# A change to a kernel

A Trainium2 kernel in raw Bass. Each change is traced through the code before it is run; then its result is given, and at the end why.

## The inputs

From the reference program:

~~~python
D_MODEL = 1024
BATCH = 1
SEQ = 1024
DEPTH = 1
DEC_BATCH = 8
DEC_SEQ = 16
PAST_LEN = 512
CHUNK = 64
N_META = 16
HEAD_DIM = 64
FOX_HEADS = 8
SWA_HEADS = 8
SWA_KV_HEADS = 2
WINDOW = 128
WINDOW_CHUNKS = WINDOW // CHUNK
SWA_BUF = min(WINDOW, PAST_LEN)
D_FF = 4 * D_MODEL
ROPE_THETA = 10000.0
Q_BLOCK = 128
EPS = 1e-6
FORGET_BIAS_INIT = 3.0
FOX_W = FOX_HEADS * HEAD_DIM
SWA_QW = SWA_HEADS * HEAD_DIM
SWA_KVW = SWA_KV_HEADS * HEAD_DIM
IN_SIZES = (FOX_W, FOX_W, FOX_W, FOX_HEADS, SWA_QW, SWA_KVW, SWA_KVW, D_MODEL, D_MODEL)
D_IN = sum(IN_SIZES)
kernel_name = "fox_swa_sink_meta_streaming_encoder_step"
_drawn_inputs = setup_inputs
def setup_inputs(seed: int = 0) -> dict:
    key = jax.random.key(seed)
    ks = jax.random.split(key, 20)
    nrm = lambda k, shape, scale: jax.random.normal(k, shape, jnp.float32) * scale
    return {
        'x_prompt': nrm(ks[0], (BATCH, SEQ, D_MODEL), 1.0),
        'x_sample': nrm(ks[1], (DEC_BATCH, DEC_SEQ, D_MODEL), 1.0),
        'cache_fox_k': nrm(ks[2], (DEPTH, DEC_BATCH, PAST_LEN, FOX_HEADS, HEAD_DIM), 1.0),
        'cache_fox_v': nrm(ks[3], (DEPTH, DEC_BATCH, PAST_LEN, FOX_HEADS, HEAD_DIM), 1.0),
        'cache_fox_logf': jax.nn.log_sigmoid(FORGET_BIAS_INIT + nrm(ks[4], (DEPTH, DEC_BATCH, PAST_LEN, FOX_HEADS), 1.0)),
        'cache_swa_k': nrm(ks[5], (DEPTH, DEC_BATCH, SWA_BUF, SWA_KV_HEADS, HEAD_DIM), 1.0),
        'cache_swa_v': nrm(ks[6], (DEPTH, DEC_BATCH, SWA_BUF, SWA_KV_HEADS, HEAD_DIM), 1.0),
        'meta_tokens': nrm(ks[7], (N_META, D_MODEL), 1.0),
        'w_in': nrm(ks[8], (DEPTH, D_MODEL, D_IN), D_MODEL ** -0.5),
        'b_forget': FORGET_BIAS_INIT + nrm(ks[9], (DEPTH, FOX_HEADS), 0.1),
        'attn_sinks': nrm(ks[10], (DEPTH, SWA_HEADS), 0.5),
        'w_o_fox': nrm(ks[11], (DEPTH, FOX_W, D_MODEL), FOX_W ** -0.5),
        'w_o_swa': nrm(ks[12], (DEPTH, SWA_QW, D_MODEL), SWA_QW ** -0.5),
        'w_out': nrm(ks[13], (DEPTH, D_MODEL, D_MODEL), D_MODEL ** -0.5),
        'g_pre_mix': 1.0 + nrm(ks[14], (DEPTH, D_MODEL), 0.05),
        'g_post_mix': 1.0 + nrm(ks[15], (DEPTH, D_MODEL), 0.05),
        'g_pre_mlp': 1.0 + nrm(ks[16], (DEPTH, D_MODEL), 0.05),
        'g_post_mlp': 1.0 + nrm(ks[17], (DEPTH, D_MODEL), 0.05),
        'w_up': nrm(ks[18], (DEPTH, D_MODEL, D_FF), D_MODEL ** -0.5),
        'w_down': nrm(ks[19], (DEPTH, D_FF, D_MODEL), D_FF ** -0.5),
    }
def setup_inputs(seed=0):
    import zlib
    import numpy as np
    out = dict(_drawn_inputs(seed))
    spreads = {}
    factors = {'attn_sinks': 8.0}
    for name, (base, spread) in spreads.items():
        noise = np.random.default_rng([zlib.crc32(name.encode()), seed]).standard_normal(out[name].shape)
        drawn = base * np.exp(spread * noise) if base else spread * noise
        out[name] = __import__('jax').numpy.asarray(drawn.astype(out[name].dtype))
    for name, factor in factors.items():
        out[name] = (out[name] * factor).astype(out[name].dtype)
    return out
~~~

## The kernel

This version passes the check below. Parts that the changes do not touch are left out, as marked.

~~~python
from contextlib import ExitStack
import concourse.bass as bass
from concourse import mybir
P = 128
F32 = mybir.dt.float32
F32R = mybir.dt.float32r
ALU = mybir.AluOpType
ACT = mybir.ActivationFunctionType
AX_X = mybir.AxisListType.X
D = 1024
KT = D // P
META, SEQ, STREAMS, NEW = 16, 1024, 8, 16
PAST, SBUF_WIN = 512, 128
SAMPLE = STREAMS * NEW
TOK = SEQ + SAMPLE
NT = META + TOK
KEYS = META + SEQ
S0 = KEYS
HEADS, DH = 8, 64
# ... lines 20 to 22 left out
SCALE = DH ** -0.5
# ... lines 24 to 30 left out
CHUNK_TOK = [(META + 384 * c, META + 384 * c + 384) for c in range(3)]
TT = TOK // P
GRP = 4
# ... lines 34 to 43 stand in the diff
GROUPS = ITEMS // 2
# ... lines 45 to 59 stand in the diff
    w = fox_w(i)
    n = -(-w // 512)
    step = -(-w // (16 * n)) * 16
# ... lines 63 to 72 stand in the diff
        out.append([(units[m // 3], m % 3) for m in range(done // 8, (done + n) // 8)])
        done += n
    assert done == 24 * len(units)
    return out
FOX_ENDS, SWA_ENDS = ends(FOX_FILL, FOX_FILL_UNITS), ends(SWA_FILL, SWA_FILL_UNITS)
FOX_CH = [sum(len(fox_chunks(m % 8)) for m in range(n)) for n in range(ITEMS + 1)]
SWA_CB = FOX_CH[ITEMS]
SAM_CB = SWA_CB + ITEMS
NORM_R = 20
TURN, V_ROUND, K_ROUND, HI = {}, {}, {}, {}
def number_rounds():
    r, hi = NORM_R, 0
    for s in range(STEPS):
        p, t = divmod(s, 16)
        if 0 <= s - 2 < ITEMS:
            TURN[s - 2] = []
            for _ in four_by_four((s - 2) % 8 + 2):
                TURN[s - 2].append(r)
# ... lines 91 to 93 left out
        if p < 4 and t in (2, 3):
            for _ in range(2 if t == 2 else 1):
                V_ROUND.setdefault(p, []).append(r)
# ... lines 97 to 103 stand in the diff
SWA_PRE, HI_PRE = number_rounds()
SWA_RB = SWA_PRE + 4
HI_SWA = HI_PRE + 7
SAM_RB = SWA_RB + ITEMS
assert SAM_RB % 2 == 0 and SAM_CB % 2 == 0 and SWA_PRE % 2 == 0
class Unit:
    def __init__(self, b, per=0, it=0):
        self.n = b + per * it if per else b
        self.slot = b % 2
        self.nth = b // 2 + (per // 2) * it if per else b // 2
def layer(nc, I, O, scratch):
    o_scr, sig_scr, h_scr = scratch
    keep = ExitStack()
    with keep:
        def sb(name, shape, dt=F32, ctx=keep):
            return ctx.enter_context(nc.sbuf_tensor(name, shape, dt))
        def sem(name):
            return keep.enter_context(nc.semaphore(name))
        gb = [keep.enter_context(nc.psum_tensor(f"gb{c}", [P, 512], F32)) for c in range(3)]
        sc = [keep.enter_context(nc.psum_tensor(f"sc{c}", [P, 512], F32)) for c in range(2)]
        tp = [keep.enter_context(nc.psum_tensor(f"tp{c}", [P, 512], F32)) for c in range(2)]
# ... lines 125 to 130 left out
        ident = sb("ident", [P, P])
        ident_r = sb("ident_r", [P, P], F32R)
        mask_r = sb("mask_r", [P, P], F32R)
        osT_rl = sb("osT_rl", [P, 3 * 384])
# ... lines 135 to 143 stand in the diff
        cst = sb("cst", [P, T_ALL], ctx=A)
        Xh = sb("Xh", [P, KT * NT], F32R, A)
# ... lines 146 to 151 left out
        qTs = sb("qTs", [P, 4 * P], ctx=A)
        kTs = sb("kTs", [P, 4 * P], ctx=A)
        vTs = sb("vTs", [P, 4 * P], ctx=A)
# ... lines 155 to 157 left out
        ckb = [sb(f"ckb{h}", [P, KEYS], ctx=F1) for h in range(2)]
# ... lines 159 to 164 left out
        qbs = sb("qbs", [P, 4 * P], ctx=A2k)
        lfT = sb("lfT", [P, 80], ctx=A2k)
        A2 = ExitStack()
        nA = [None, sb("nA1", [P, NT], ctx=A2)]
        kk = [sb(f"kk{s}", [P, KEYS], F32R, A2) for s in range(2)]
        qs = [sb(f"qs{s}", [P, 1024], F32R, A2) for s in range(2)]
        A0 = ExitStack()
        lz, le, lw_, ll, ld = (sb(f"lf{c}", [8, NT], ctx=A0) for c in range(5))
        lone, cum_lf = sb("lone", [8, KEYS], ctx=A0), sb("cum_lf", [8, KEYS], ctx=A0)
        A0.close()
# ... lines 175 to 180 stand in the diff
        nB = sb("nB", [P, NT], ctx=A2)
        nC = sb("nC", [P, NT], ctx=A2)
        oT = osT_rl[:, 0:SEQ]
        sh = u[0][:, 512:912]
        A2.close()
        A3 = ExitStack()
# ... lines 187 to 192 left out
        KwT = sb("KwT", [P, P], ctx=A3)
        kvn = sb("kvn", [P, 10 * NEW], ctx=A3)
        vn = sb("vn", [NEW, 5 * P], ctx=A3)
        Ps = sb("Ps", [P, 5 * P], ctx=A3)
        Pw = sb("Pw", [P, 272], ctx=A3)
        PTs = sb("PTs", [P, 8 * P], ctx=A3)
# ... lines 199 to 205 stand in the diff
        A3.close()
        A2k.close()
# ... lines 208 to 250 left out
        bank_free = [sem(f"bank_free{c}") for c in range(3)]
        tp_full = sem("tp_full")
        tp_free = [sem(f"tp_free{s}") for s in range(2)]
        tp_hi = sem("tp_hi")
        sc_full, sc_free = sem("sc_full"), sem("sc_free")
        cst_in, cst_r, id_in, gpre_in = sem("cst_in"), sem("cst_r"), sem("id_in"), sem("gpre_in")
        x_in = [sem(f"x_in{t}") for t in range(10)]
        g_in, ssq_done, rstd_done, x_chain = sem("g_in"), sem("ssq_done"), sem("rstd_done"), sem("x_chain")
        sq_done, xs_done, x_hi, x_lo = sem("sq_done"), sem("xs_done"), sem("x_hi"), sem("x_lo")
        lf_chain, lf_act, lf_done, cum_out = sem("lf_chain"), sem("lf_act"), sem("lf_done"), sem("cum_out")
        ckb_in = [sem(f"ckb_in{h}") for h in range(2)]
        zero_s, one_set, tail_zero = sem("zero_s"), sem("one_set"), sem("tail_zero")
# ... lines 263 to 272 stand in the diff
        c_in = [sem(f"c_in{e}") for e in range(2)]
        sam_free, s_stage, s_cs, s_red = sem("sam_free"), sem("s_stage"), sem("s_cs"), sem("s_red")
        s_exp, s_sum, s_scl = sem("s_exp"), sem("s_sum"), sem("s_scl")
        sg_in = [sem(f"sg_in{e}") for e in range(2)]
        o_hi, o_lo, m_sum, m_hi, m_lo = sem("o_hi"), sem("o_lo"), sem("m_sum"), sem("m_hi"), sem("m_lo")
        wo_hi, wo_lo = sem("wo_hi"), [sem(f"wo_lo{e}") for e in range(2)]
        g2_in, g3_in, rv_done = sem("g2_in"), sem("g3_in"), sem("rv_done")
        xr_in = [sem(f"xr_in{e}") for e in range(2)]
        dn_full, dn_free = sem("dn_full"), sem("dn_free")
        hT_full, hT_free, h_hi = sem("hT_full"), [sem(f"hT_free{e}") for e in range(2)], sem("h_hi")
        h_done, hn_done, sq_a, sq_b = sem("h_done"), sem("hn_done"), sem("sq_a"), sem("sq_b")
        h_out = [sem(f"h_out{e}") for e in range(2)]
# ... lines 285 to 296 left out
        def load(sp, U, parts):
            if not isinstance(U.n, int) or U.n >= 2:
                sp.wait_ge(w_lo, U.n - 1)
            dst = raw[U.slot][:, :].rearrange("p (k n) -> p k n", k=KT)
# ... lines 301 to 311 left out
        def gemm(pe, U, c, cols, between=()):
# ... lines 313 to 333 left out
        def four(bank):
            return bank[:, :].rearrange("p (j n) -> p j n", j=4)
        XROWS = [META] + [P] * 9
        XCOL = [0] + [META + P * t for t in range(9)]
        XSRC = [I["meta_tokens"]] + [I["x_prompt"][0, P * t:P * t + P, :] for t in range(8)] + [
            I["x_sample"].rearrange("b l d -> (b l) d")]
        def norm_sp(sp):
            sp.dma_start(ident[:, :], I["cst"][:, C_ID:C_ID + P]).then_inc(id_in, 16)
            for t in range(10):
                sp.dma_start(xt[t][0:XROWS[t], :], XSRC[t]).then_inc(x_in[t], 16)
                if t == FIRST - 1:
# ... lines 345 to 351 stand in the diff
            sp.dma_start(bf, I["b_forget"].rearrange("o h -> h o")).then_inc(g_in, 16)
            for h in range(HEADS):
                row = (h % 4) * 32 + (h // 4) * 16
                sp.dma_start(sinkrow[row:row + 16, :], I["attn_sinks"][:, h:h + 1].to_broadcast([16, 1])).then_inc(g_in, 16)
        FIRST = 4
        def norm_act(act):
            def square(t):
# ... lines 359 to 361 left out
                nc.scalar.activation(junk[0:XROWS[t], :], xt[t][0:XROWS[t], :], ACT.Square,
                                     accum_out=ssq[0:XROWS[t], t:t + 1]).then_inc(ssq_done, 1)
# ... lines 364 to 397 left out
        def norm_dve(v):
# ... lines 399 to 401 left out
            for t in range(11):
                if t in (0, FIRST):
                    a, b, at_ = (0, FIRST, 1) if t == 0 else (FIRST, 10, 6)
                    v.wait_ge(ssq_done, b)
                    nc.vector.tensor_scalar(var[:, a:b], ssq[:, a:b], 1.0 / D, EPS, ALU.mult, ALU.add).then_inc(x_chain, 1)
                    v.wait_ge(x_chain, at_ + 1)
                    nc.vector.reciprocal(rv[:, a:b], var[:, a:b]).then_inc(rstd_done, 1)
                    rsqrt_dve(v, (a, b), at_ + 1, sq_done, 1 if t == 0 else 2)
                    v.wait_ge(gpre_in, 16)
                if t < 10:
                    n = XROWS[t]
                    nc.vector.scalar_tensor_tensor(xt[t][0:n, :], xt[t][0:n, :], rstd[0:n, t:t + 1], gpre[0:n, :],
                                                   ALU.mult, ALU.mult).then_inc(xs_done, 1)
                if t >= 1:
                    s, n, c0 = t - 1, XROWS[t - 1], XCOL[t - 1]
                    for h in range(2):
                        v.wait_ge(x_hi, 2 * s + h + 1)
# ... lines 419 to 427 stand in the diff
                n = XROWS[t]
                pe.wait_ge(xs_done, t + 1)
                for h in range(2):
                    if t:
                        pe.wait_ge(tp_free[h], t)
# ... lines 433 to 435 left out
                    last.then_inc(tp_full, 1)
# ... lines 437 to 442 left out
        class Count:
            def __init__(self, b, per=0, it=0):
                self.slot = b % 2
                self.n = b + per * it if per else b
                self.half = b // 2 + (per // 2) * it if per else b // 2
        def later(base, d):
            return Count(base[0] + d, base[1], base[2])
        def positive(x):
            return not isinstance(x, int) or x > 0
        def round_fill(pe, R, blocks, n=P, m=P):
            if positive(R.half):
                pe.wait_ge(tp_free[R.slot], R.half)
            for j, src in enumerate(blocks):
                last = nc.tensor.transpose(four(tp[R.slot])[0:n, j, 0:m], src, ident[0:m, 0:m])
            last.then_inc(tp_full, 1)
# ... lines 458 to 468 left out
        def part(t, reg, size, c0=0):
            if isinstance(reg, int):
                return t[:, c0 + reg * size:c0 + reg * size + size]
            return t[:, bass.ds(reg * size + c0, size)]
# ... lines 473 to 551 left out
        def unit_kept(eng, m):
            for c in range(3):
                eng.wait_ge(bank_free[c], m + 1)
        def q_keep(act, m, c, p):
            a, b = CHUNK_ALL[c]
            if c == 0 and p >= 2:
# ... lines 558 to 564 stand in the diff
                v.wait_ge(k_kept, p)
                v.wait_ge(k_hi, 2 * p)
                v.wait_ge(tp_full, K_ROUND[p - 1][-1] + 1)
            gemm_wait(v, Unit(m), c)
            nc.vector.tensor_copy(nB[:, a:b], gb[c][:, 0:b - a]).then_inc(bank_free[c], 1)
        def v_keep(v, m, c, p):
            a, b = CHUNK_ALL[c]
            if c == 0 and p >= 1:
                v.wait_ge(v_kept, p)
                v.wait_ge(tp_full, V_ROUND[p - 1][-1] + 1)
            gemm_wait(v, Unit(m), c)
            nc.vector.tensor_copy(nC[:, a:b], gb[c][:, 0:b - a]).then_inc(bank_free[c], 1)
# ... lines 577 to 583 left out
        def gate_act(act, U, c, g):
# ... lines 585 to 587 left out
            nc.scalar.activation(sig[:, 384 * c:384 * c + 384], gb[c][:, 0:384], ACT.Tanh,
                                 scale=0.5).then_inc(bank_free[c], 1)
        def gate_store(sp, U, g):
# ... lines 591 to 594 left out
            dst = sig_scr[g * P:g * P + P, :] if isinstance(g, int) else sig_scr[bass.ds(g * P, P), :]
            sp.dma_start(dst, sig[:, :]).then_inc(sig_out, 16)
        sh = u[0][:, 512:912]
        def rope_act(act, U, c, m, scale):
            a, b = CHUNK_ALL[c]
            gemm_wait(act, U, c)
            if positive(m):
                act.wait_ge(rope_b, m)
            for h in range(4):
                o = h ^ 1
                nc.scalar.activation(sh[32 * h:32 * h + 32, 0:b - a], gb[c][32 * o:32 * o + 32, 0:b - a],
                                     ACT.Copy, scale=scale).then_inc(rope_sh, 1)
        def rope_dve(v, U, c, m, scale, dst):
            a, b = CHUNK_ALL[c]
            v.wait_ge(rope_sh, m * 4 + 4)
            nc.vector.scalar_tensor_tensor(dst[:, a:b], gb[c][:, 0:b - a], scale, nB[:, a:b],
                                           ALU.mult, ALU.mult).then_inc(bank_free[c], 1)
# ... lines 612 to 626 left out
        def q_split_dve(v, M):
            p, h, c0 = M // 4, M % 4 // 2, META + 512 * (M % 2)
            hp = slice(DH * h, DH * h + DH)
            v.wait_ge(q_hi, 2 * M + 2)
            for x in (0, DH):
                nc.vector.tensor_tensor(qs[M % 2][x:x + DH, 512:1024], nA[p % 2][hp, c0:c0 + 512],
                                        qs[M % 2][hp, 0:512].bitcast(F32), ALU.subtract).then_inc(q_lo, 1)
# ... lines 634 to 639 left out
        def k_split_dve(v, H):
            hp = slice(DH * (H % 2), DH * (H % 2) + DH)
            lp = slice(DH - DH * (H % 2), P - DH * (H % 2))
            v.wait_ge(k_hi, H + 1)
            nc.vector.tensor_tensor(kk[H % 2][lp, :], nB[hp, 0:KEYS], kk[H % 2][hp, :].bitcast(F32),
                                    ALU.subtract).then_inc(k_lo, 1)
# ... lines 646 to 652 left out
        def fox_scores_pe(pe, n):
            H, i = fox_at(n)
# ... lines 655 to 660 left out
            for j, (a, b) in enumerate(fox_chunks(i)):
                C = Count(FOX_CH[n] + j)
                bank = chunk_slot(pe, C)
# ... lines 664 to 669 left out
        def fox_max_dve(v, n):
            H, i = fox_at(n)
            us, ms, parts = u[n % 2], 3 * (n % 4), fox_chunks(i)
            if n >= 2:
                v.wait_ge(tp_full, TURN[n - 2][-1] + 1)
            if i == 0:
                v.wait_ge(ckb_in[H % 2], 16 * (H // 2) + 16)
# ... lines 677 to 699 stand in the diff
                pool.wait_ge(tp_full, TURN[n - 2][-1] + 1)
# ... lines 701 to 710 stand in the diff
            if n == 0 and j == 0:
                act.wait_ge(cum_out, 16)
            if n % 2 == 0 and j == 0 and n >= 2:
                act.wait_ge(pv_done, n // 2)
            R = Count(TURN[n][j])
            act.wait_ge(tp_full, R.n + 1)
            nc.scalar.activation(PTh3[:, a:b, x:x + P], four(tp[R.slot])[:, 0:b - a, :], ACT.Copy).then_inc(tp_hi, 1)
# ... lines 718 to 724 left out
        def fox_values_pe(pe, G):
            H, e = G // 4, G % 4
# ... lines 727 to 743 left out
        def fox_out_dve(v, G):
            H, e = G // 4, G % 4
            o = 2 * P * (G % 2)
            if e == 0 and H >= 2:
                v.wait_ge(o_out[H % 2], 16 * (H // 2))
            v.wait_ge(o_half, G + 1)
            nc.vector.tensor_tensor(oT[DH * (H % 2):DH * (H % 2) + DH, 2 * P * e:2 * P * e + 2 * P], po[0:DH, o:o + 2 * P],
                                    tmp[0:DH, :], ALU.add).then_inc(o_done, 1)
# ... lines 752 to 758 left out
        def k_round_pe(pe, p, r):
            if r == 0:
                unit_kept(pe, u_k(p))
            round_fill(pe, Count(K_ROUND[p][r]), [nB[:, c:c + P] for c in KVB[4 * r:4 * r + 4]])
# ... lines 763 to 776 left out
        def k_round_act(act, p, r):
            R = Count(K_ROUND[p][r])
            if r == 0:
                act.wait_ge(kv_out, 96 * p + 48)
            act.wait_ge(tp_full, R.n + 1)
            w = P * len(KVB[4 * r:4 * r + 4])
            nc.scalar.activation(tm[:, 512 * r:512 * r + w], tp[R.slot][:, 0:w], ACT.Copy).then_inc(tp_free[R.slot], 1)
# ... lines 784 to 789 left out
        def fox_pe(pe):
            for s in range(STEPS):
                p, t = divmod(s, 16)
                n, fill = s - 2, FOX_FILL[s]
                if s >= 4 and s % 2 == 0:
                    fox_values_pe(pe, s // 2 - 2)
                at_ = 0
                if 0 <= n < ITEMS:
                    for j in range(len(TURN[n])):
                        if j == 2:
                            at_ = fill // 2
                            fill_pe(pe, FOX_FILL, FOX_FILL_UNITS, s, 0, at_)
                        fox_turn_pe(pe, n, j)
                if s < ITEMS:
                    fox_scores_pe(pe, s)
                if p < 4 and t in (2, 3):
                    for r in ((0, 1) if t == 2 else (2,)):
                        m = min(at_ + 2, fill)
# ... lines 808 to 818 stand in the diff
                p, t = divmod(s, 16)
                n = s - 2
                if s >= 4 and s % 2 == 0:
                    half_act(act, s // 2 - 2, s // 2 - 2)
                if 0 <= n < ITEMS:
                    for j in range(len(TURN[n])):
                        fox_turned_act(act, n, j)
                if s < ITEMS:
                    fox_exp_act(act, s)
# ... lines 828 to 835 stand in the diff
                    k_split_act(act, (s + 4) // 8)
                for m, c in FOX_ENDS[s]:
                    if m in GATES:
                        gate_act(act, Unit(m), c, GATES.index(m))
# ... lines 840 to 846 stand in the diff
            for s in range(STEPS):
# ... lines 848 to 858 stand in the diff
                if s < ITEMS:
                    fox_max_dve(v, s)
# ... lines 861 to 870 stand in the diff
                            v.wait_ge(tab_in, 32)
# ... lines 872 to 883 stand in the diff
                p, t = divmod(s, 16)
                if s < ITEMS:
                    fox_tail_pool(pool, s)
                for m, c in FOX_ENDS[s]:
                    if m == U_KB:
                        if c == 0:
                            pool.wait_ge(tab_in, 32)
# ... lines 891 to 902 stand in the diff
                if s % 8 == 4 and 2 <= (s + 4) // 8 < 8:
# ... lines 904 to 924 left out
        def pre_round_pe(pe, j):
# ... lines 926 to 930 left out
            if j < 3:
                src = [nA[1][:, c:c + P] for c in vb_blocks] + [kbT[:, S0 - P:S0], kbT[:, S0:S0 + P]]
# ... lines 933 to 937 left out
            last.then_inc(tp_full, 1)
        def pre_pe(pe):
            for c in range(3):
                gemm(pe, Unit(U_VB), c, CHUNK_ALL[c])
            for c in range(3):
                gemm(pe, Unit(U_QB0), c, CHUNK_ALL[c], [lambda j=j: pre_round_pe(pe, j) for j in ((0, 1), (2,), (3,))[c]])
        def pre_act(act):
            act.wait_ge(rope_b, 3)
            for g in range(2):
                gp = slice(DH * g, DH * g + DH)
                nc.scalar.activation(kk[g][gp, :], kbT[gp, 0:KEYS], ACT.Copy).then_inc(k_hi, 1)
# ... lines 949 to 955 stand in the diff
                if c == 1:
                    qb_split_act(act, 0)
            hi(act, Unit(U_QB0 + 2))
            R = Count(SWA_PRE + 3)
            act.wait_ge(tp_full, R.n + 1)
            nc.scalar.activation(lfT[:, :], tp[R.slot][:, 0:80], ACT.Copy).then_inc(tp_free[R.slot], 1)
        def pre_round_act(act, j):
            R = Count(SWA_PRE + j)
            act.wait_ge(tp_full, R.n + 1)
            if j == 0:
                nc.scalar.activation(Vs4[0:META, :, 0:1, 0:DH], heads_of(tp[R.slot], 0, 1)[0:META], ACT.Copy).then_inc(tp_hi, 1)
            a, b = (1, 4) if j == 0 else (0, 4) if j == 1 else (0, 1)
            nc.scalar.activation(Vs4[:, :, 4 * j + a:4 * j + b, 0:DH], heads_of(tp[R.slot], a, b), ACT.Copy).then_inc(tp_hi, 1)
            nc.scalar.activation(vball[:, 512 * j:512 * j + 512], tp[R.slot][:, :], ACT.Copy).then_inc(tp_hi, 1)
        def pre_dve(v):
            for c in range(3):
                vb_keep(v, c)
            for g in range(2):
                gp, lp = slice(DH * g, DH * g + DH), slice(DH - DH * g, P - DH * g)
                v.wait_ge(k_hi, 8 + g + 1)
# ... lines 976 to 982 stand in the diff
                if c == 1:
                    qb_split_dve(v, 0)
        def pre_round_dve(v, j):
            R = Count(SWA_PRE + j)
            v.wait_ge(tp_hi, HI_PRE + (3, 5, 7)[j])
            if j == 0:
                nc.vector.tensor_tensor(Vs4[0:META, :, 0:1, DH:P], heads_of(tp[R.slot], 0, 1)[0:META],
                                        Vs4[0:META, :, 0:1, 0:DH].bitcast(F32), ALU.subtract).then_inc(vs_done, 1)
            a, b = (1, 4) if j == 0 else (0, 4) if j == 1 else (0, 1)
            nc.vector.tensor_tensor(Vs4[:, :, 4 * j + a:4 * j + b, DH:P], heads_of(tp[R.slot], a, b),
                                    Vs4[:, :, 4 * j + a:4 * j + b, 0:DH].bitcast(F32), ALU.subtract).then_inc(tp_free[R.slot], 1)
# ... lines 994 to 1011 left out
        def swa_at(n):
            return n // 16, n % 16 // 2, n % 2
        def qb_split_act(act, M):
            u_, c0 = M // 4, META + 2 * P * (M % 4)
# ... lines 1016 to 1022 left out
        def qb_split_dve(v, M):
            u_, c0 = M // 4, META + 2 * P * (M % 4)
            v.wait_ge(q_hi, 32 + 4 * M + 4)
            for h in range(2):
                hp = slice(DH * h, DH * h + DH)
                for x in (0, DH):
                    nc.vector.tensor_tensor(qs[M % 2][x:x + DH, 512 + 2 * P * h:512 + 2 * P * h + 2 * P],
                                            nA[u_ % 2][hp, c0:c0 + 2 * P],
                                            qs[M % 2][hp, 2 * P * h:2 * P * h + 2 * P].bitcast(F32),
                                            ALU.subtract).then_inc(q_lo, 1)
        def swa_scores_pe(pe, n):
            u_, i, h = swa_at(n)
# ... lines 1035 to 1039 left out
            bank = chunk_slot(pe, Count(SWA_CB + n))
            qc = 2 * P * h + P * (i % 2)
            s0 = META + P * (i - 1)
            for a, b, c in ((0, META + P, 0),) if i == 0 else ((0, META, 0), (META, META + 2 * P, s0)):
                nc.tensor.matmul(bank[:, a:b], qs[M % 2][:, qc:qc + P], kk[g][:, c:c + b - a], start=True, stop=False)
                last = nc.tensor.matmul(bank[:, a:b], qs[M % 2][:, 512 + qc:512 + qc + P], kk[g][:, c:c + b - a],
                                        start=False, stop=True)
# ... lines 1047 to 1087 stand in the diff
        def swa_turned_act(act, n):
            a, b, x = swa_place(n)
            R = Count(SWA_RB + n)
            if n % 2 == 0 and n >= 4:
                act.wait_ge(pv_done, GROUPS + n // 2 - 1)
            act.wait_ge(tp_full, R.n + 1)
            nc.scalar.activation(PTh3[:, a:b, x:x + P], four(tp[R.slot])[:, 0:b - a, :], ACT.Copy).then_inc(tp_hi, 1)
# ... lines 1095 to 1100 left out
        def swa_values_pe(pe, G):
            u_, i = G // 8, G % 8
# ... lines 1103 to 1113 left out
        def swa_out_dve(v, G):
            u_, i = G // 8, G % 8
            o = 2 * P * (G % 2)
            if G == 0:
                v.wait_ge(o_out[0], 16 * 4)
                v.wait_ge(o_out[1], 16 * 4)
            elif i % 4 == 0:
                v.wait_ge(o_out[i // 4], 16 * (4 + u_))
            v.wait_ge(o_half, GROUPS + G + 1)
            for h in range(2):
                nc.vector.tensor_tensor(oT[DH * h:DH * h + DH, P * i:P * i + P], po[0:DH, o + P * h:o + P * h + P],
                                        tmp[0:DH, P * h:P * h + P], ALU.add).then_inc(o_done, 1)
# ... lines 1126 to 1138 left out
        def swa_act(act):
            for s in range(STEPS):
# ... lines 1141 to 1144 left out
                if s < ITEMS:
                    swa_exp_act(act, s)
                if s % 4 == 1 and (s + 3) // 4 < 16:
                    qb_split_act(act, (s + 3) // 4)
                for m, c in SWA_ENDS[s]:
# ... lines 1150 to 1194 stand in the diff
        def swa_sp(sp):
            for s in range(STEPS):
# ... lines 1197 to 1278 left out
        def sam_rest_pe(pe, S, following):
# ... lines 1280 to 1286 left out
                def turn_new(R, ks):
# ... lines 1288 to 1291 left out
                    last.then_inc(tp_full, 1)
# ... lines 1293 to 1296 left out
                bank = chunk_slot(pe, S.chunk(0))
                nsel = cst[0:8, T_NSEL:T_NSEL + P]
                nc.tensor.matmul(bank[:, :], nsel, cs[:, 0:512], start=True, stop=False)
                for j in range(4):
                    last = nc.tensor.matmul(bank[:, :], qz[:, P * j:P * j + P], KcT[:, 512 * j:512 * j + 512],
                                            start=False, stop=(j == 3))
# ... lines 1303 to 1309 stand in the diff
                for a, keys in ((32, kbT[:, 0:META]), (48, KwT[:, :]), (176, kvn[:, 8 * NEW:9 * NEW])):
                    last = nc.tensor.matmul(bank[:, a:a + keys.shape[1]], qzs[:, :], keys, start=True, stop=True)
# ... lines 1312 to 1314 left out
                round_fill(pe, S.round(8), [Ps[:, P * t:P * t + P] for t in range(4)])
# ... lines 1316 to 1424 left out
        def sg_load(sp, s, f, reg=None):
# ... lines 1426 to 1581 left out
        def norm_var(v, ss, w, r, add=None):
# ... lines 1583 to 1949 left out
        def _(pool):
            for n in range(2):
# ... lines 1952 to 1961 stand in the diff
            attention_done(pool)
            for t_ in (qz, qzs, Ps, Pw):
                nc.gpsimd.memset(t_[:, :], 0.0).then_inc(zero_s, 1)
# ... lines 1965 to 2031 left out
def tables():
    import numpy as np
    cst = np.zeros((P, C_ALL), np.float32)
# ... lines 2035 to 2046 left out
    half = DH // 2
# ... lines 2048 to 2062 left out
def kernel(**inputs):
# ... lines 2064 to 2067 left out
    arrays, I = {}, {}
# ... lines 2069 to 2071 left out
        I[name] = nc.dram_tensor(f"in_{name}", a.shape, F32, kind="ExternalInput").ap()
    for name in ("w_in", "w_o_fox", "w_o_swa", "w_out", "w_up", "w_down"):
        I[name] = I[name].rearrange("o k n -> (o k) n")
# ... lines 2075 to 2084 left out
~~~

## The check

Each version is built for the chip and then run in the instruction-level simulator with its race detector on. The run must end, and the outputs must be finite and agree with the reference within bounds. A version can fail by a data race, a semaphore race, a deadlock, NaN or inf, wrong values, a read of memory that it has not written, or a refusal by the build. The simulator fills memory that was never written with NaN and refuses most reads of bytes that still belong to an earlier tile.

## Change 1, to the kernel above

~~~diff
--- before.py
+++ after.py
@@ -34,10 +34,9 @@
 NGRP = DFF // (GRP * P)
 C_ID, C_MASK, C_BAND, C_BAND0, C_NEW, C_SEL, C_NSEL = 0, 128, 256, 528, 672, 688, 1712
 C_ALL = 1840
-T_NSEL = C_SEL
-T_ALL = C_SEL + P
-U_F, U_Q0, U_K0, U_V0 = 0, 1, 2, 3
-U_G3, U_KB, U_VB, U_QB0 = 16, 17, 18, 19
+T_BAND, T_BAND0, T_NEW, T_NSEL, T_ALL = 0, C_BAND0 - C_BAND, C_NEW - C_BAND, C_SEL - C_BAND, C_SEL - C_BAND + P
+U_F = 0
+U_KB, U_VB, U_QB0 = 16, 17, 18
 U_SAM = 27
 U_MIX = U_SAM + 8
 ITEMS = 64
@@ -45,15 +44,15 @@
 STEPS = ITEMS + 3
 KVB = [P * j for j in range(9)] + [KEYS]
 def u_q(p):
-    return U_Q0 if p == 0 else 4 * p
+    return 3 * p + 1
+def u_k(p):
+    return 3 * p + 2
 def u_v(p):
-    return U_V0 if p == 0 else 4 * p + 1
-def u_k(p):
-    return U_K0 if p == 0 else 4 * p + 2
+    return 3 * p + 3
 def u_gate(g):
-    return 4 * g + 7 if g < 3 else U_G3 if g == 3 else (21, 23, 25, 26)[g - 4]
+    return 13 + g if g < 3 else (20, 22, 24, 25, 26)[g - 3]
 def u_qb(u):
-    return (U_QB0, 20, 22, 24)[u]
+    return (U_QB0, 19, 21, 23)[u]
 def fox_w(i):
     return META + P * (i + 1)
 def fox_chunks(i):
@@ -63,10 +62,10 @@
     return [(a, min(a + step, w)) for a in range(0, w, step)]
 def four_by_four(n):
     return [(a, min(a + 4, n)) for a in range(0, n, 4)]
-FOX_FILL = [6] * 48 + [2, 1] * 8 + [8] * 3
-FOX_FILL_UNITS = list(range(4, 18))
-SWA_FILL = [3] * 48 + [2, 1] * 8 + [0] * 3
-SWA_FILL_UNITS = list(range(20, 27))
+FOX_FILL = [4, 5] * 32 + [8] * 3
+FOX_FILL_UNITS = list(range(4, 17))
+SWA_FILL = [3] * 64 + [0] * 3
+SWA_FILL_UNITS = list(range(19, 27))
 def ends(fill, units):
     out, done = [], 0
     for n in fill:
@@ -97,7 +96,7 @@
                 hi += 2
                 HI[r] = hi
                 r += 1
-        if p < 4 and t in (6, 7, 8):
+        if p < 4 and t in (5, 6, 7):
             K_ROUND.setdefault(p, []).append(r)
             r += 1
     return r, hi
@@ -135,9 +134,9 @@
         osT = osT_rl[:, 0:8 * SAMPLE]
         rl, rl2 = [osT_rl[:, 0:384], osT_rl[:, 384:768]], osT_rl[:, 768:1152]
         small = sb("small", [P, 160])
-        mx, nm, ssum, rinv = small[:, 0:12], small[:, 12:16], small[:, 16:24], small[:, 24:28]
-        esink, sinkcur, bf = small[:, 28:32], small[:, 32:34], small[0:8, 34:35]
-        sinkb, sinkrow = small[:, 36:44], small[:, 44:45]
+        mx, nm, ssum, rinv = small[:, 0:12], small[:, 12:16], small[:, 16:20], small[:, 20:24]
+        bf = small[0:8, 34:35]
+        sinkb, sinkrow, nsink = small[:, 36:44], small[:, 44:45], small[:, 24:32]
         ssq, var, rv, rstd = small[:, 48:60], small[:, 60:72], small[:, 72:84], small[:, 84:96]
         nt1, nt2, ssq2 = small[:, 96:108], small[:, 108:120], small[:, 120:140]
         A = ExitStack()
@@ -175,6 +174,7 @@
         Vs = sb("Vs", [P, 18 * P], F32R, A2)
         u = [sb(f"u{s}", [P, 9 * P], ctx=A2) for s in range(2)]
         tmp = sb("tmp", [P, 2 * P], ctx=A2)
+        dg = [sb(f"dg{s}", [P, P], ctx=A2) for s in range(2)]
         PTh = sb("PTh", [P, 18 * P], F32R, A2)
         PTl = sb("PTl", [P, 18 * P], F32R, A2)
         nA[0] = sb("nA0", [P, NT], ctx=A2)
@@ -199,7 +199,7 @@
         one8 = sb("one8", [8, 512], ctx=A3)
         lf16 = sb("lf16", [8, NEW], ctx=A3)
         cs = sb("cs", [8, 528], ctx=A3)
-        sb("before_first_caches", [P, 3072], ctx=A3)
+        sb("before_first_caches", [P, 3328], ctx=A3)
         clf = sb("clf", [P, 2 * 32], ctx=A3)
         kw[0], vw[0] = sb("kw0", [P, P], ctx=A3), sb("vw0", [P, P], ctx=A3)
         kc[0], vc[0] = sb("kc0", [P, 4 * 512], ctx=A3), sb("vc0", [P, 4 * 512], ctx=A3)
@@ -263,10 +263,10 @@
         q_kept, k_kept, v_kept = sem("q_kept"), sem("k_kept"), sem("v_kept")
         q_hi, q_lo, k_hi, k_lo, vs_done = sem("q_hi"), sem("q_lo"), sem("k_hi"), sem("k_lo"), sem("vs_done")
         kv_out, tab_in = sem("kv_out"), sem("tab_in")
-        nm_done, p_done, sum_inv, p_scaled = sem("nm_done"), sem("p_done"), sem("sum_inv"), sem("p_scaled")
+        p_done, sum_inv, dg_done = sem("p_done"), sem("sum_inv"), sem("dg_done")
         pv_done, o_half, o_done = sem("pv_done"), sem("o_half"), sem("o_done")
         o_out = [sem(f"o_out{x}") for x in range(2)]
-        es_done, tot_done, mx_done = sem("es_done"), sem("tot_done"), sem("mx_done")
+        sink_set = sem("sink_set")
         sig_done, sig_out = sem("sig_done"), sem("sig_out")
         rope_sh, rope_a, rope_b = sem("rope_sh"), sem("rope_a"), sem("rope_b")
         vb_kept, qb_kept, kb_out = sem("vb_kept"), sem("qb_kept"), sem("kb_out")
@@ -345,7 +345,8 @@
                     sp.dma_start(gpre[:, :], I["g_pre_mix"].to_broadcast([P, D])).then_inc(gpre_in, 16)
                     load(sp, Unit(0), cols_of(I["w_in"], COL_F))
             load(sp, Unit(1), cols_of(I["w_in"], COL_QA))
-            sp.dma_start(cst[:, 0:C_SEL], I["cst"][:, 0:C_SEL]).then_inc(cst_in, 16)
+            sp.dma_start(cst[:, 0:T_NSEL], I["cst"][:, C_BAND:C_SEL]).then_inc(cst_in, 16)
+            sp.dma_start(nC[:, 0:P], I["cst"][:, C_MASK:C_MASK + P]).then_inc(cst_in, 16)
             sp.dma_start(cst[:, T_NSEL:T_ALL], I["cst"][:, C_NSEL:C_NSEL + P]).then_inc(cst_in, 16)
             sp.wait_ge(x_chain, 1)
             sp.dma_start(sinkb, I["attn_sinks"].to_broadcast([P, HEADS])).then_inc(g_in, 16)
@@ -419,9 +420,10 @@
                         nc.vector.tensor_tensor(Xl3[:, 4 * h:4 * h + 4, c0:c0 + n], four(tp[h])[:, :, 0:n],
                                                 Xh3[:, 4 * h:4 * h + 4, c0:c0 + n].bitcast(F32),
                                                 ALU.subtract).then_inc(tp_free[h], 1)
-            v.wait_ge(cst_in, 32)
-            nc.vector.tensor_copy(mask_r[:, :], cst[:, C_MASK:C_MASK + P]).then_inc(cst_r, 1)
+            v.wait_ge(cst_in, 48)
+            nc.vector.tensor_scalar(mask_r[:, :], nC[:, 0:P], -1.0, None, ALU.mult).then_inc(cst_r, 1)
             v.wait_ge(g_in, 16 * 10)
+            nc.vector.tensor_scalar(nsink, sinkb, -1.0, None, ALU.mult).then_inc(cst_r, 1)
         def norm_pe(pe):
             pe.wait_ge(id_in, 16)
             def turn(t):
@@ -558,7 +560,7 @@
                 act.wait_ge(q_kept, p - 1)
                 act.wait_ge(q_lo, 8 * (p - 1))
             gemm_wait(act, Unit(m), c)
-            nc.scalar.activation(nA[p % 2][:, a:b], gb[c][:, 0:b - a], ACT.Copy, scale=SCALE).then_inc(bank_free[c], 1)
+            nc.scalar.activation(nA[p % 2][:, a:b], gb[c][:, 0:b - a], ACT.Copy, scale=-SCALE).then_inc(bank_free[c], 1)
         def k_keep(v, m, c, p):
             a, b = CHUNK_ALL[c]
             if c == 0 and p >= 1:
@@ -677,23 +679,27 @@
             for j, (a, b) in enumerate(parts):
                 C = Count(FOX_CH[n] + j)
                 v.wait_ge(sc_full, C.n + 1)
-                nc.vector.tensor_tensor_reduce(us[:, a:b], sc[C.slot][:, 0:b - a], ckb[H % 2][:, a:b], 1.0, -3e38,
-                                               ALU.subtract, ALU.max, mx[:, ms + j:ms + j + 1]).then_inc(sc_free, 1)
-            v.wait_ge(sc_free, FOX_CH[n + 1])
-            nc.vector.tensor_reduce(nm[:, n % 4:n % 4 + 1], mx[:, ms:ms + len(parts)], AX_X, ALU.max,
-                                    negate=True).then_inc(nm_done, 1)
+                if j:
+                    v.wait_ge(sc_free, C.n)
+                least = mx[:, ms + j - 1:ms + j] if j else 3e38
+                nc.vector.tensor_tensor_reduce(us[:, a:b], sc[C.slot][:, 0:b - a], ckb[H % 2][:, a:b], 1.0, least,
+                                               ALU.add, ALU.min, mx[:, ms + j:ms + j + 1]).then_inc(sc_free, 1)
         def fox_exp_act(act, n):
-            us = u[n % 2][:, 0:fox_w(n % 8)]
-            act.wait_ge(nm_done, n + 1)
-            nc.scalar.activation(us, us, ACT.Exp, bias=nm[:, n % 4:n % 4 + 1],
+            us, m = u[n % 2][:, 0:fox_w(n % 8)], 3 * (n % 4) + len(fox_chunks(n % 8)) - 1
+            act.wait_ge(sc_free, FOX_CH[n + 1])
+            nc.scalar.activation(us, us, ACT.Exp, bias=mx[:, m:m + 1], scale=-1.0,
                                  accum_out=ssum[:, n % 4:n % 4 + 1]).then_inc(p_done, 1)
-        def fox_inv_dve(v, n):
+        def inv_dve(v, n):
             v.wait_ge(p_done, n + 1)
             nc.vector.reciprocal(rinv[:, n % 4:n % 4 + 1], ssum[:, n % 4:n % 4 + 1]).then_inc(sum_inv, 1)
-        def fox_scale_dve(v, n):
-            us = u[n % 2][:, 0:fox_w(n % 8)]
             v.wait_ge(sum_inv, n + 1)
-            nc.vector.tensor_scalar(us, us, rinv[:, n % 4:n % 4 + 1], None, ALU.mult).then_inc(p_scaled, 1)
+            nc.vector.tensor_scalar(dg[n % 2][:, :], ident[:, :], rinv[:, n % 4:n % 4 + 1], None, ALU.mult).then_inc(dg_done, 1)
+        def turn_pe(pe, R, n, cols):
+            if positive(R.half):
+                pe.wait_ge(tp_free[R.slot], R.half)
+            for j, c in enumerate(cols):
+                last = nc.tensor.matmul(four(tp[R.slot])[:, j, :], u[n % 2][:, c:c + P], dg[n % 2][:, :], start=True, stop=True)
+            last.then_inc(tp_full, 1)
         def fox_tail_pool(pool, n):
             i = n % 8
             if n >= 2:
@@ -701,10 +707,10 @@
             nc.gpsimd.memset(u[n % 2][:, fox_w(i):P * (i + 2)], 0.0).then_inc(tail_zero, 1)
         def fox_turn_pe(pe, n, j):
             if j == 0:
-                pe.wait_ge(p_scaled, n + 1)
+                pe.wait_ge(dg_done, n + 1)
                 pe.wait_ge(tail_zero, n + 1)
             a, b = four_by_four(n % 8 + 2)[j]
-            round_fill(pe, Count(TURN[n][j]), [u[n % 2][:, P * m:P * m + P] for m in range(a, b)])
+            turn_pe(pe, Count(TURN[n][j]), n, [P * m for m in range(a, b)])
         def fox_turned_act(act, n, j):
             a, b = four_by_four(n % 8 + 2)[j]
             x = P * (n % 2)
@@ -808,11 +814,11 @@
                         fill_pe(pe, FOX_FILL, FOX_FILL_UNITS, s, at_, m)
                         at_ = m
                         v_round_pe(pe, p, r)
-                if p < 4 and t in (6, 7, 8):
-                    m = min(at_ + 3, fill)
+                if p < 4 and t in (5, 6, 7):
+                    m = min(at_ + 2, fill)
                     fill_pe(pe, FOX_FILL, FOX_FILL_UNITS, s, at_, m)
                     at_ = m
-                    k_round_pe(pe, p, t - 6)
+                    k_round_pe(pe, p, t - 5)
                 fill_pe(pe, FOX_FILL, FOX_FILL_UNITS, s, at_, fill)
         def fox_act(act):
             for s in range(STEPS):
@@ -828,8 +834,8 @@
                 if p < 4 and t in (2, 3):
                     for r in ((0, 1) if t == 2 else (2,)):
                         v_round_act(act, p, r)
-                if p < 4 and t in (6, 7, 8):
-                    k_round_act(act, p, t - 6)
+                if p < 4 and t in (5, 6, 7):
+                    k_round_act(act, p, t - 5)
                 if s % 4 == 1 and (s + 3) // 4 < 16:
                     q_split_act(act, (s + 3) // 4)
                 if s % 8 == 4 and (s + 4) // 8 < 8:
@@ -840,7 +846,7 @@
                     elif m == U_KB:
                         rope_act(act, Unit(m), c, c, 1.0)
                     elif m in (u_q(1), u_q(2), u_q(3)):
-                        q_keep(act, m, c, m // 4)
+                        q_keep(act, m, c, (m - 1) // 3)
                     if c == 2:
                         hi(act, Unit(m + 2))
         def fox_dve(v):
@@ -848,11 +854,7 @@
                 p, t = divmod(s, 16)
                 n = s - 2
                 if 0 <= s - 1 < ITEMS:
-                    fox_inv_dve(v, s - 1)
-                if s >= 4 and s % 2 == 0:
-                    fox_out_dve(v, s // 2 - 2)
-                if 0 <= s - 1 < ITEMS:
-                    fox_scale_dve(v, s - 1)
+                    inv_dve(v, s - 1)
                 if 0 <= n < ITEMS:
                     for j in range(len(TURN[n])):
                         fox_turned_dve(v, n, j)
@@ -861,10 +863,12 @@
                 if p < 4 and t in (2, 3):
                     for r in ((0, 1) if t == 2 else (2,)):
                         v_round_dve(v, p, r)
-                if s % 4 == 1 and (s + 3) // 4 < 16:
-                    q_split_dve(v, (s + 3) // 4)
-                if s % 8 == 4 and (s + 4) // 8 < 8:
-                    k_split_dve(v, (s + 4) // 8)
+                if s % 4 == 2 and (s + 2) // 4 < 16:
+                    q_split_dve(v, (s + 2) // 4)
+                if s % 8 == 5 and (s + 3) // 8 < 8:
+                    k_split_dve(v, (s + 3) // 8)
+                if s >= 4 and s % 2 == 0:
+                    fox_out_dve(v, s // 2 - 2)
                 for m, c in FOX_ENDS[s]:
                     if m == U_KB:
                         if c == 0:
@@ -872,12 +876,12 @@
                             v.wait_ge(kv_out, 4 * 96)
                         rope_dve(v, Unit(m), c, c, 1.0, kbT)
                     elif m in (u_v(1), u_v(2), u_v(3)):
-                        v_keep(v, m, c, m // 4)
+                        v_keep(v, m, c, (m - 1) // 3)
                     elif m in (u_k(1), u_k(2), u_k(3)):
-                        k_keep(v, m, c, m // 4)
-        def fox_keep_pool(pool, p, m, sem_, dst, src):
+                        k_keep(v, m, c, (m - 1) // 3)
+        def fox_keep_pool(pool, p, m, sem_, dst, src, sign):
             unit_kept(pool, m)
-            nc.gpsimd.tensor_copy(part(dst, p, P), src[:, S0:S0 + P]).then_inc(sem_, 1)
+            nc.gpsimd.tensor_scalar(part(dst, p, P), src[:, S0:S0 + P], sign, None, ALU.mult).then_inc(sem_, 1)
         def fox_pool(pool):
             pool.wait_ge(lf_done, 1)
             for s in range(STEPS):
@@ -891,12 +895,12 @@
                         rope_pool(pool, Unit(m), c, c, kbT)
                     if c == 2:
                         lo(pool, Unit(m + 2))
-                if p < 3 and t == 4:
-                    fox_keep_pool(pool, p + 1, u_q(p + 1), q_kept, qTs, nA[(p + 1) % 2])
-                if p < 3 and t == 8:
-                    fox_keep_pool(pool, p + 1, u_v(p + 1), v_kept, vTs, nC)
-                if p < 3 and t == 12:
-                    fox_keep_pool(pool, p + 1, u_k(p + 1), k_kept, kTs, nB)
+                if p < 3 and t == 6:
+                    fox_keep_pool(pool, p + 1, u_q(p + 1), q_kept, qTs, nA[(p + 1) % 2], -1.0)
+                if p < 3 and t == 11:
+                    fox_keep_pool(pool, p + 1, u_k(p + 1), k_kept, kTs, nB, 1.0)
+                if p < 3 and t == 15:
+                    fox_keep_pool(pool, p + 1, u_v(p + 1), v_kept, vTs, nC, 1.0)
         def fox_sp(sp):
             for s in range(STEPS):
                 p, t = divmod(s, 16)
@@ -949,7 +953,7 @@
             hi(act, Unit(U_VB + 2))
             act.wait_ge(pv_done, GROUPS)
             for c in range(3):
-                rope_act(act, Unit(U_QB0), c, 3 + c, SCALE)
+                rope_act(act, Unit(U_QB0), c, 3 + c, -SCALE)
                 if c < 2:
                     for j in ((0, 1), (2,))[c]:
                         pre_round_act(act, j)
@@ -976,7 +980,7 @@
                 nc.vector.tensor_tensor(kk[g][lp, :], kbT[gp, 0:KEYS], kk[g][gp, :].bitcast(F32),
                                         ALU.subtract).then_inc(k_lo, 1)
             for c in range(3):
-                rope_dve(v, Unit(U_QB0), c, 3 + c, SCALE, nA[0])
+                rope_dve(v, Unit(U_QB0), c, 3 + c, -SCALE, nA[0])
                 if c < 2:
                     for j in ((0, 1), (2,))[c]:
                         pre_round_dve(v, j)
@@ -1047,41 +1051,32 @@
             last.then_inc(sc_full, 1)
         def swa_max_dve(v, n):
             u_, i, h = swa_at(n)
-            b, bias = (META + P, C_BAND0) if i == 0 else (META + 2 * P, C_BAND)
+            b, bias = (META + P, T_BAND0) if i == 0 else (META + 2 * P, T_BAND)
             C, ms = Count(SWA_CB + n), 3 * (n % 4)
             if n >= 2:
                 v.wait_ge(tp_full, SWA_RB + n - 1)
             v.wait_ge(sc_full, C.n + 1)
             nc.vector.tensor_tensor_reduce(u[n % 2][:, 0:b], sc[C.slot][:, 0:b], cst[:, bias:bias + b], 1.0,
-                                           sinkb[:, 2 * u_ + h:2 * u_ + h + 1], ALU.subtract, ALU.max,
+                                           nsink[:, 2 * u_ + h:2 * u_ + h + 1], ALU.add, ALU.min,
                                            mx[:, ms:ms + 1]).then_inc(sc_free, 1)
-            v.wait_ge(sc_free, C.n + 1)
-            nc.vector.tensor_scalar(nm[:, n % 4:n % 4 + 1], mx[:, ms:ms + 1], -1.0, None, ALU.mult).then_inc(nm_done, 1)
+        def swa_sink_pool(pool, n):
+            u_, i, h = swa_at(n)
+            b = META + P if i == 0 else META + 2 * P
+            if n >= 2:
+                pool.wait_ge(tp_full, SWA_RB + n - 1)
+            nc.gpsimd.tensor_copy(u[n % 2][:, b:b + 1], nsink[:, 2 * u_ + h:2 * u_ + h + 1]).then_inc(sink_set, 1)
         def swa_exp_act(act, n):
             u_, i, h = swa_at(n)
-            us = u[n % 2][:, 0:META + P if i == 0 else META + 2 * P]
-            m = nm[:, n % 4:n % 4 + 1]
-            act.wait_ge(nm_done, ITEMS + n + 1)
-            nc.scalar.activation(us, us, ACT.Exp, bias=m, accum_out=ssum[:, n % 4:n % 4 + 1]).then_inc(p_done, 1)
-            nc.scalar.activation(esink[:, n % 4:n % 4 + 1], sinkb[:, 2 * u_ + h:2 * u_ + h + 1], ACT.Exp,
-                                 bias=m).then_inc(es_done, 1)
-        def swa_total_dve(v, n):
-            s_, t_ = slice(n % 4, n % 4 + 1), slice(4 + n % 4, 5 + n % 4)
-            v.wait_ge(p_done, ITEMS + n + 1)
-            v.wait_ge(es_done, n + 1)
-            nc.vector.tensor_tensor(ssum[:, t_], ssum[:, s_], esink[:, s_], ALU.add).then_inc(tot_done, 1)
-        def swa_inv_dve(v, n):
-            v.wait_ge(tot_done, n + 1)
-            nc.vector.reciprocal(rinv[:, n % 4:n % 4 + 1], ssum[:, 4 + n % 4:5 + n % 4]).then_inc(sum_inv, 1)
-        def swa_scale_dve(v, n):
-            us = u[n % 2][:, 0:META + P if n % 16 < 2 else META + 2 * P]
-            v.wait_ge(sum_inv, ITEMS + n + 1)
-            nc.vector.tensor_scalar(us, us, rinv[:, n % 4:n % 4 + 1], None, ALU.mult).then_inc(p_scaled, 1)
+            us, m = u[n % 2][:, 0:META + P + 1 if i == 0 else META + 2 * P + 1], 3 * (n % 4)
+            act.wait_ge(sc_free, SWA_CB + n + 1)
+            act.wait_ge(sink_set, n + 1)
+            nc.scalar.activation(us, us, ACT.Exp, bias=mx[:, m:m + 1], scale=-1.0,
+                                 accum_out=ssum[:, n % 4:n % 4 + 1]).then_inc(p_done, 1)
         def swa_slices(i):
             return (0, META) if i == 0 else (0, META, META + P)
         def swa_turn_pe(pe, n):
-            pe.wait_ge(p_scaled, ITEMS + n + 1)
-            round_fill(pe, Count(SWA_RB + n), [u[n % 2][:, c:c + P] for c in swa_slices(n % 16 // 2)])
+            pe.wait_ge(dg_done, ITEMS + n + 1)
+            turn_pe(pe, Count(SWA_RB + n), n, swa_slices(n % 16 // 2))
         def swa_place(n):
             x, b = P * (n % 2), 3 * (n // 2 % 2)
             return b, b + len(swa_slices(n % 16 // 2)), x
@@ -1150,45 +1145,43 @@
                     if m in GATES:
                         gate_act(act, Unit(m), c, GATES.index(m))
                     else:
-                        u_ = (m - 18) // 2
-                        rope_act(act, Unit(m), c, 3 + 3 * u_ + c, SCALE)
+                        u_ = (m - 17) // 2
+                        rope_act(act, Unit(m), c, 3 + 3 * u_ + c, -SCALE)
                     if c == 2:
                         hi(act, Unit(m + 2))
         def swa_dve(v):
             for s in range(STEPS):
                 if 0 <= s - 1 < ITEMS:
-                    swa_total_dve(v, s - 1)
-                if s >= 4 and s % 2 == 0:
-                    swa_out_dve(v, s // 2 - 2)
-                if 0 <= s - 1 < ITEMS:
-                    swa_inv_dve(v, s - 1)
-                if 0 <= s - 1 < ITEMS:
-                    swa_scale_dve(v, s - 1)
+                    inv_dve(v, ITEMS + s - 1)
                 if 0 <= s - 2 < ITEMS:
                     swa_turned_dve(v, s - 2)
                 if s < ITEMS:
                     swa_max_dve(v, s)
-                if s % 4 == 1 and (s + 3) // 4 < 16:
-                    qb_split_dve(v, (s + 3) // 4)
+                if s % 4 == 2 and (s + 2) // 4 < 16:
+                    qb_split_dve(v, (s + 2) // 4)
+                if s >= 4 and s % 2 == 0:
+                    swa_out_dve(v, s // 2 - 2)
                 for m, c in SWA_ENDS[s]:
                     if m not in GATES:
-                        u_ = (m - 18) // 2
+                        u_ = (m - 17) // 2
                         if c == 0 and u_ == 1:
                             v.wait_ge(vb_kept, 1)
-                        rope_dve(v, Unit(m), c, 3 + 3 * u_ + c, SCALE, nA[u_ % 2])
+                        rope_dve(v, Unit(m), c, 3 + 3 * u_ + c, -SCALE, nA[u_ % 2])
                 if s % 16 == 10:
                     qbs_dve(v, s // 16)
         def qbs_dve(v, u_):
             v.wait_ge(rope_b, 3 + 3 * u_ + 3)
             for h in range(2):
                 g, r = (2 * u_ + h) // 4, (2 * u_ + h) % 4
-                nc.vector.tensor_copy(qbs[DH * g:DH * g + DH, P * r:P * r + P],
-                                      nA[u_ % 2][DH * h:DH * h + DH, S0:S0 + P]).then_inc(qb_kept, 1)
+                nc.vector.tensor_scalar(qbs[DH * g:DH * g + DH, P * r:P * r + P], nA[u_ % 2][DH * h:DH * h + DH, S0:S0 + P],
+                                        -1.0, None, ALU.mult).then_inc(qb_kept, 1)
         def swa_pool(pool):
             for s in range(STEPS):
+                if s < ITEMS:
+                    swa_sink_pool(pool, s)
                 for m, c in SWA_ENDS[s]:
                     if m not in GATES:
-                        u_ = (m - 18) // 2
+                        u_ = (m - 17) // 2
                         rope_pool(pool, Unit(m), c, 3 + 3 * u_ + c, nA[u_ % 2])
                     if c == 2:
                         lo(pool, Unit(m + 2))
@@ -1303,7 +1296,7 @@
                 last.then_inc(sc_full, 1)
                 bank = chunk_slot(pe, S.chunk(1))
                 nc.tensor.matmul(bank[:, 0:NEW], nsel, cs[:, 512:528], start=True, stop=False)
-                nc.tensor.matmul(bank[:, 0:NEW], ident[:, :], cst[:, C_NEW:C_NEW + NEW], start=False, stop=False)
+                nc.tensor.matmul(bank[:, 0:NEW], ident[:, :], cst[:, T_NEW:T_NEW + NEW], start=False, stop=False)
                 for j in range(4):
                     nc.tensor.matmul(bank[:, 0:NEW], qz[:, P * j:P * j + P], kvn[:, NEW * j:NEW * j + NEW],
                                      start=False, stop=(j == 3))
@@ -1952,10 +1945,10 @@
                 lo(pool, Unit(n))
             for n in range(2, 5):
                 lo(pool, Unit(n))
-            fox_keep_pool(pool, 0, 1, q_kept, qTs, nA[0])
+            fox_keep_pool(pool, 0, 1, q_kept, qTs, nA[0], -1.0)
             lo(pool, Unit(5))
-            fox_keep_pool(pool, 0, 2, k_kept, kTs, nB)
-            fox_keep_pool(pool, 0, 3, v_kept, vTs, nC)
+            fox_keep_pool(pool, 0, 2, k_kept, kTs, nB, 1.0)
+            fox_keep_pool(pool, 0, 3, v_kept, vTs, nC, 1.0)
             fox_pool(pool)
             pre_pool(pool)
             swa_pool(pool)
~~~

### Trace

1. Hunks in order.
- Constants: `cst` keeps only bands, new mask and NSEL. Units are renumbered q, k, v per pair. Gate 3 moves to the SWA fill.
- Fills: `[4, 5] * 32 + [8] * 3` over units 4..16, and `[3] * 64` over 19..26.
- K rounds move to t = 5, 6, 7.
- `small`: `nsink` takes columns 24:32; `esink`, `sinkcur` go.
- `dg` is two [P, P] tiles; the A3 filler grows to 3328.
- `dg_done`, `sink_set` replace five semaphores.
- The mask lands in `nC`; `cst_in` 48; mask and sinks are negated.
- q is scaled by `-SCALE`; reductions become add/min; Exp gets `scale=-1.0`.
- Turns become matmuls with `dg`. DVE order and Pool keeps move. A sink column joins `u`. Sample uses `T_NEW`.

2. Do the numbers close? FOX fill: 9*32 + 24 = 312 = 13*24. SWA: 192 = 8*24. Units: q/k/v are 1..12, gates 13, 14, 15, KB 16, VB 17, QB 18, 19, 21, 23, gates 20, 22, 24, 25, 26. Every number 0..26 is used once, and `(m - 17) // 2` maps 19, 21, 23 to 1, 2, 3. The removed `U_G3`, `esink`, `sinkcur` have no printed reader left.

3. Space. `cst` was 816 columns and is now 432 + 128 = 560, so 1024 bytes fewer. `dg` adds 2*512 bytes. The filler grows by 256 columns, 1024 bytes. Both stacks end where they did, and the prefetched caches stay 1024 bytes further past the A2 tiles. This balances.

4. Offsets. T_BAND 0..272, T_BAND0 272..416, T_NEW 416..432, NSEL 432..560. The first DMA fills `cst[:, 0:T_NSEL]` with 432 source columns. Three DMAs give 48, the value awaited.

5. Can the mask DMA into `nC` hit something live? From the A0 base: Vs 9216, u 9216, tmp 1024, dg 1024, PTh and PTl 18432, nA0 4672, nB 4672: `nC` starts near 48256. A0 holds 5*4672 + 2*4160 = 31680 bytes, so it ends before. The placement of `xt` is left out. The DVE reads the mask before its later `v_keep`-style writes to `nC`.

6. Does `dg` meet a live `lf` tile? It lies at 19456..20480, inside `ld` (18688..23360). The first write waits `p_done` 1, behind Exp, `sc_free`, the maximum and `ckb_in` 16, so behind the cumulative sums' trip through DRAM. Later readers of `ld` are not printed; this access is the one to remember. `cst_r` also gains an increment; its waits are left out, and on the DVE's in-order queue the mask's increment comes first.

7. Signs in fox. Scores are -s, the mask is negated and positive. `ALU.add` of ckb gives -(s - ckb), `ALU.min` gives -max, and Exp with scale -1 and bias min gives exp(s - ckb - max). Chunk j starts from column j-1 after `v.wait_ge(sc_free, C.n)`; for n = 0, j = 0 the start is 3e38. Exp waits `sc_free` at FOX_CH[n+1] and reads the last chunk's column. Pool multiplies kept q by -1.0, and `qbs_dve` does too. RoPE scales both its products by `-SCALE`. Signs agree.

8. Signs in SWA. The band was subtracted, now added to -s; the start is -sink. The column at b holds -sink, so Exp adds exp(sink - max) to the sum. Turns read columns 0, 16, 144 plus 128, that is below 272; for i = 0 below 144. Column b never enters a turn.

9. Pool's write of column b. For n = 2 it waits `tp_full` SWA_RB + 1, which is turn 0 completed. For n = 0, 1 there is no wait: could fox turns 62 and 63 still read column 144? Pool first runs `pre_pool`; its RoPE of QB0 consumes `sh`, which Act writes only after `act.wait_ge(pv_done, GROUPS)`. The Pool wait itself is left out, but it must follow that shift to read it. Exp waits `sink_set` n+1; the DVE writes 0:b only, a disjoint range.

10. The turn. `u[:, c:c+P]` as stationary and the diagonal as moving give u.T times diag(1/sum): the scaled transpose, keys by queries. Tails are zeroed before (`tail_zero`), values are at most 1, so no NaN enters. Four start=True matmuls share a bank; the Trainium skill (PSUM) says first_mm clears bits, not data, and each slice is finished in one group. Operands are fp32 in SBUF, legal.

11. `dg[n % 2]` reuse: item n+2 is written at DVE step n+3. At step n+2 the DVE passed the turned half of item n, which waits `tp_hi` after `tp_full`. Item 64 at SWA step 1 follows item 62 the same way. `sum_inv` and `p_done` run on past 64; `inv_dve(v, ITEMS + s - 1)` matches.

12. Fill timing. Cumulative: 4, 9, 13, 18, 22, 27, 31, 36, 40, 45, 49, 54, 58, 63, 67, 72. q1 ends at steps 1, 3, 5; k1 at 7, 8, 10; v1 at 12, 14, 15; then the pattern repeats each 16 steps. Pool keeps at 6, 11, 15 follow. `k_keep` c0 at step 7 waits the K round of step 7: PE runs 2 fills, then that round, without needing the k_keep. It waits `k_hi` 2: head 1 splits at step 4, its DVE half at 5. k split of head 2 at 12, 13 follows step 10. V rounds at 18, 19 follow step 15. q2 at step 17 waits `q_lo` 8, reached at step 10. KB ends at 64, 65, 66.

13. Act's first K round at t = 5 waits `kv_out` 96p + 48. The V stores are on SP, in left-out lines; V rounds finish at t = 3, so they can be issued before.

14. Later DVE order. `fox_out_dve` now follows the maximum; PE values and Act's half at step s need nothing after it in that step. SWA: qb2 overwrites nA[0] at step 18, past split M = 3 (steps 9, 10) and `qbs_dve` at 10; qb3 overwrites nA[1] at 34, past 26. Pool's sink at step s waits turn s-2, which needs `dg_done` from step s-1. No cycle appears.

15. Weighing: no fault on the printed lines. The riskiest new accesses are the mask's landing in `nC` and `dg` over `ld`; the second is closed by `v.wait_ge(p_done, n + 1)` behind `ckb_in`. Residual doubt sits in left-out SP schedules and `cst_r` waits. The forecast is a pass.

Verdict before the run: it passes the check (chance of passing: 77 in 100).

### Result

The version passed the check. It also gave the right result on a Trainium2 chip.

## Why change 1 passed

A near version deadlocked:

~~~text
DeadlockException: Deadlock detected!
simulate(): machine quiescent with 47 timeline(s) still parked — deadlock:
  core 0 I-117: parked on SemWait { wait: SyncWait { sync_type: semaphore, id: 109, ant_name: Some("tp_free0"), wait_mode: sem_ge_imm, wait_value: Some(18), wait_reg: None }, receive_overhead_ns: 0 }
  core 0 I-3577: parked on SemWait { wait: SyncWait { sync_type: semaphore, id: 108, ant_name: Some("tp_full"), wait_mode: sem_ge_imm, wait_value: Some(35), wait_reg: None }, receive_overhead_ns: 11 }
[cut]
~~~

From that version to this one:

~~~diff
--- before.py
+++ after.py
@@ -63,5 +63,5 @@
 def four_by_four(n):
     return [(a, min(a + 4, n)) for a in range(0, n, 4)]
-FOX_FILL = [5, 4] * 32 + [8] * 3
+FOX_FILL = [4, 5] * 32 + [8] * 3
 FOX_FILL_UNITS = list(range(4, 17))
 SWA_FILL = [3] * 64 + [0] * 3
@@ -200,5 +200,5 @@
         lf16 = sb("lf16", [8, NEW], ctx=A3)
         cs = sb("cs", [8, 528], ctx=A3)
-        sb("before_first_caches", [P, 3072], ctx=A3)
+        sb("before_first_caches", [P, 3328], ctx=A3)
         clf = sb("clf", [P, 2 * 32], ctx=A3)
         kw[0], vw[0] = sb("kw0", [P, P], ctx=A3), sb("vw0", [P, P], ctx=A3)
~~~

The tightest place is `k_keep` for chunk 0 of pair 1. It waits `v.wait_ge(tp_full, K_ROUND[p - 1][-1] + 1)`. Counting rounds from `NORM_R = 20`, pair 0's K rounds are 28, 31 and 34, at steps 5, 6 and 7, so the wait is for 35.

`FOX_FILL = [4, 5] * 32` has sums 4, 9, 13, 18, 22, 27, 31, 36. Chunk 0 of unit 5 needs 32, so it ends at step 7. By then the DVE has passed `fox_turned_dve` for item 5 (rounds 32, 33). PE can therefore get `tp_free0` 17 and fill round 34.

With `[5, 4]` the sums reach 32 at step 6. The DVE then waits for 35 at the end of step 6, before its halves of rounds 32 and 33. PE needs the release of round 32 to fill round 34: a cycle.

The message agrees. `tp_full` 35 means that round 34 was never filled; the parked instruction is likely `k_keep`. `k_round_act` waits for the same value, but Act stops before it, at `fox_exp_act` of item 7, whose `sc_free` count needs the DVE's step 7. `tp_free0` 18 is the release after round 34, likely awaited by a store. PE's own wait is not in the uncut lines.

The rule, a wait must not precede in queue order the work it depends on, comes from the code; the message confirms the round. The filler hunk plays no part in this deadlock; its effect alone was not run.

The trace in hindsight. Step 12 decided it: "k_keep c0 at step 7 waits the K round of step 7". Its sums and ends recount correctly, though it leaves out the DVE's release of round 32, which PE needs before round 34.

Step 3 is false in "stay 1024 bytes further past the A2 tiles": `cst` lost 1024 bytes, `dg` added 1024 and the filler added 1024, so the caches' distance from the A2 end changes by 0.

Step 7's sign of the mask, step 9's `pre_pool` order, step 13's SP stores and step 5's place of `xt` rested on left-out lines. The pass, in simulator and on the chip, settles the results there for these runs, including the doubts over `cst_r` and the SP schedule.

To carry over. When a fill schedule or a round's step moves, sum the fills and find the step at which each chunk ends. Then check that the evacuating engine's wait for a later round does not stand before its own release of the bank which that round needs.
